# A change to a kernel

A Trainium2 kernel in Tile. Each change is traced through the code before it is run; then its result is given, and at the end why.

## The inputs

From the reference program:

~~~python
D_MODEL = 1024
BATCH = 1
SEQ = 256
DEPTH = 2
MIX_WIDTH = D_MODEL // 2
RET_HEADS = 4
RET_V_DIM = MIX_WIDTH // RET_HEADS
RET_QK_DIM = RET_V_DIM // 2
RET_CHUNK = 128
SC_WIDTH = MIX_WIDTH
SC_KERNEL = 3
CF_WIDTH = MIX_WIDTH
CF_KERNEL = 31
N_BRANCH = 3
D_FF = int(round(8 * D_MODEL / 3 / 256)) * 256
FFN_KERNEL = 3
ROPE_BASE = 10000.0
EPS = 1e-6
IN_SIZES = [RET_HEADS * RET_QK_DIM, RET_HEADS * RET_QK_DIM, MIX_WIDTH, MIX_WIDTH,
            SC_WIDTH, SC_WIDTH, SC_WIDTH, CF_WIDTH, CF_WIDTH, N_BRANCH * D_MODEL]
IN_WIDTH = sum(IN_SIZES)
M_HEADS = 4
M_HEAD_DIM = 128
M_WIDTH = M_HEADS * M_HEAD_DIM
M_CONV = 4
M_CHUNK = 128
M_INIT = -1e30
ROPE_DIM = 64
ROPE_THETA = 10000.0
S_HEADS = 8
S_HEAD_DIM = ROPE_DIM
S_WIDTH = S_HEADS * S_HEAD_DIM
S_KV_RANK = 256
IDX_HEADS = 4
IDX_DIM = ROPE_DIM
IDX_TOPK_MAX = 256
S_QBLOCK = 64
DA_HEADS = 4
DA_HEAD_DIM = ROPE_DIM
DA_V_DIM = 2 * DA_HEAD_DIM
DA_WIDTH = DA_HEADS * DA_V_DIM
DA_QBLOCK = 128
BRANCH_WIDTH = 512
def setup_inputs(seed=0):
    out = dict(first_inputs(seed))
    for name, value in second_inputs(seed + 1).items():
        if name != "x":
            out[name + "_2"] = value
    return out
def setup_inputs(seed=0):
    import zlib
    import numpy as np
    out = dict(_drawn_inputs(seed))
    spreads = {}
    factors = {'cf_ln_b': 6.186,
     'norm_mix_g_2': 4.091,
     'b_gate_2': 8.0,
     'mlstm_conv_b_2': 8.0,
     'mlstm_norm_g_2': 8.0,
     'dsa_kv_norm_g_2': 8.0,
     'dsa_q_norm_g_2': 8.0,
     'dsa_k_norm_g_2': 8.0,
     'diff_q_norm_g_2': 8.0,
     'diff_k_norm_g_2': 8.0,
     'diff_out_norm_g_2': 8.0,
     'norm_ffn_g_2': 5.181}
    for name, (base, spread) in spreads.items():
        noise = np.random.default_rng([zlib.crc32(name.encode()), seed]).standard_normal(out[name].shape)
        drawn = base * np.exp(spread * noise) if base else spread * noise
        out[name] = __import__('jax').numpy.asarray(drawn.astype(out[name].dtype))
    for name, factor in factors.items():
        out[name] = (out[name] * factor).astype(out[name].dtype)
    return out
~~~

## The kernel

This version passes the check below. Parts that the changes do not touch are left out, as marked.

~~~python
import math
from contextlib import ExitStack, nullcontext
import numpy as np
import concourse.bass as bass
import concourse.bacc as bacc
import concourse.tile as tile
from concourse import mybir
from concourse._compat import with_exitstack
F32 = mybir.dt.float32
F32R = mybir.dt.float32r
AF = mybir.ActivationFunctionType
OP = mybir.AluOpType
AX = mybir.AxisListType
P = 128
T = 256
D = 1024
KD = D // P
FF = 2816
KF = FF // P
DEPTH = 2
EPS = 1e-6
CB = 8
CW = CB * P
NEG = -1e30
NOKEY = -3.0e38
TAKEN = -3.4e38
# ... lines 27 to 33 left out
_o = 0
for _n, _s in (("mqk", 1024), ("mv", 512), ("mo", 512), ("mif", 8), ("sq", 512), ("ckv", 256),
               ("iq", 256), ("ik", 64), ("iw", 4), ("dq", 512), ("dk", 512), ("dv", 512),
               ("gate", 3072)):
    OFF2[_n] = _o
    _o += _s
WHOLE = (0, 2, 2, 2, 2, 0, 0, 0)
COLUMNS = ((0, 2), (2, 2), (4, 2), (6, 1), (7, 1))
BRANCHES1 = (("g", 1), ("o", 1), ("g", 0), ("o", 0), ("g", 2), ("o", 2))
BRANCHES2 = (("g", 0), ("o", 0), ("g", 2), ("g", 1), ("o", 2), ("o", 1))
def _cols(off, n):
    return np.arange(off, off + n)
def ffn_up(arr, l):
    t = [[_cols(i * P, P), _cols(FF + i * P, P)] for i in range(KF)]
    return [(arr, (l,), "B", KD, c) for c in [t[0] + t[1], t[2] + t[3]] + t[4:]]
def plan():
    jobs = []
    def seg(arr, idx, nk, off, n, step=256):
        for i in range(0, n, step):
            jobs.append((arr, idx, "B", nk, [_cols(off + i + j, P) for j in range(0, step, P)]))
    def last_singly(arr, idx, nk):
        seg(arr, idx, nk, 0, D - 256)
        seg(arr, idx, nk, D - 256, 256, P)
    for l in range(DEPTH):
        seg("w_in", (l,), KD, OFF1["cfb"], 512, 512)
        seg("w_in", (l,), KD, OFF1["cfa"], 512, 512)
        for s, n in (("q", 256), ("k", 256)):
            seg("w_in", (l,), KD, OFF1[s], n)
        jobs.append(("w_in", (l,), "A", KD, _cols(OFF1["v"], 512)))
        for s, n in (("scc", 512), ("scx", 512), ("scb", 512), ("g", 512)):
            seg("w_in", (l,), KD, OFF1[s], n)
        for what, b in BRANCHES1:
            if what == "g":
                seg("w_in", (l,), KD, OFF1["gate"] + b * D, D)
            else:
                seg(("w_ret_out", "w_sc_out", "w_cf_out")[b], (l,), 4, 0, D)
        last_singly("w_o", (l,), KD)
        jobs += ffn_up("w_up", l)
        last_singly("w_down", (l,), KF)
    for l in range(DEPTH):
        w = "w_in_2"
        misc = np.full(P, -1)
        misc[:64] = _cols(OFF2["ik"], 64)
        misc[64:72] = _cols(OFF2["mif"], 8)
        misc[72:76] = _cols(OFF2["iw"], 4)
        jobs.append((w, (l,), "B", KD, [_cols(OFF2[s] + j, P) for s in ("iq", "ckv") for j in (0, P)]))
        seg(w, (l,), KD, OFF2["mqk"], 512, 512)
        jobs.append((w, (l,), "B", KD, [misc]))
        seg(w, (l,), KD, OFF2["mqk"] + 512, 512)
        jobs.append((w, (l,), "A", KD, _cols(OFF2["mv"], 512)))
        seg(w, (l,), KD, OFF2["mo"], 512)
        seg(w, (l,), KD, OFF2["dq"], 512)
        seg(w, (l,), KD, OFF2["dk"], 512)
        jobs.append((w, (l,), "A", KD, _cols(OFF2["dv"], 512)))
        seg("dsa_w_kv_up_2", (l,), 2, 0, 512)
        jobs.append(("dsa_w_kv_up_2", (l,), "A", 2, _cols(512, 512)))
        seg(w, (l,), KD, OFF2["sq"], 512)
        for what, b in BRANCHES2:
            if what == "g":
                seg(w, (l,), KD, OFF2["gate"] + b * D, D)
            else:
                seg("w_branch_2", (l, b), 4, 0, D)
        seg("w_out_2", (l,), KD, 0, D)
        jobs += ffn_up("w_gate_up_2", l)
        if l + 1 < DEPTH:
            seg("w_down_2", (l,), KF, 0, D)
        else:
            last_singly("w_down_2", (l,), KF)
    return jobs
# ... lines 103 to 129 left out
def n_chunks():
    n = 0
    for _, _, kind, nk, cols in plan():
        n += nk * (len(cols) if kind == "B" else 4)
    return -(-n // CB)
def _fm(v):
    return np.ascontiguousarray(np.asarray(v, np.float32).reshape(-1, P).T)
def _rows4(v):
    out = np.zeros((P, 1), np.float32)
    out[:len(v), 0] = v
    return out
def pack_params(inputs=None):
    off, parts = {}, []
    pos = 0
    def add(name, n, f):
        nonlocal pos
        off[name] = (pos, n)
        pos += n
        if inputs is not None:
            a = f()
            assert a.shape == (P, n), (name, a.shape, n)
            parts.append(a)
# ... lines 152 to 160 left out
    for l in range(DEPTH):
# ... lines 162 to 173 left out
        add(("b_f", l), 1, lambda: _rows4(np.asarray(g["mlstm_gate_b_2"][l])[4:]))
    return off, pos, (np.concatenate(parts, axis=1) if parts else None)
def make_consts():
    off, parts = {}, []
    pos = 0
    def add(name, a):
        nonlocal pos
        a = np.asarray(a, np.float32)
        if a.shape[0] < P:
            a = np.concatenate([a, np.zeros((P - a.shape[0],) + a.shape[1:], np.float32)])
        a = a.reshape(P, -1)
        off[name] = (pos, a.shape[1])
        pos += a.shape[1]
        parts.append(a)
    add("ident", np.eye(P))
    inv = (np.float32(1.0) / np.power(np.float32(10000.0), np.arange(0, 64, 2, dtype=np.float32) / np.float32(64))).astype(np.float32)
# ... lines 190 to 192 left out
    add("cos", np.tile(cos, (4, 1)))
# ... lines 194 to 214 left out
    add("sel", sel)
    return off, pos, np.concatenate(parts, axis=1)
def make_decay():
    dec = np.zeros((P, 4, 384))
    m = np.arange(P)[:, None]
    n = np.arange(T)[None, :]
    for h in range(4):
        gam = np.float64(np.float32(1.0) - np.float32(2.0) ** np.float32(-5.0 - h))
        d = np.where(n >= m, gam ** np.maximum(n - m, 0), 0.0) * 0.125
        dec[:, h, :256] = d
        dec[:, h, 256:] = d[:, :P]
    return dec.reshape(P, 4 * 384).astype(np.float32)
def whole_chunks():
    out, n, i = set(), 0, 0
    for _, _, kind, nk, cols in plan():
        if kind == "B" and len(cols) == 4:
            out.update(range(n // CB, n // CB + WHOLE[i // 2]))
            i += 1
        n += nk * (len(cols) if kind == "B" else 4)
    return out
class Weights:
    RAW = 4
    BUF = 4
    def __init__(self, g, stream):
        self.g, self.stream = g, stream
        self.n = stream.shape[0]
        self.raw, self.parts = {}, {}
        self.loaded = self.conv = 0
        self.cur = 0
        self.whole = whole_chunks()
        self.first = False
    def cuts(self, c):
        return [slice(0, CW // 2), slice(CW // 2, CW)] if c == 0 else [slice(0, CW)]
    def load_to(self, c):
        nc = self.g.nc
        while self.loaded < min(c, self.n):
            r = self.g.wpool.tile([P, CW], F32, name="wraw", tag="wraw", bufs=self.RAW)
            for h in self.cuts(self.loaded):
                nc.sync.dma_start(r[:, h], self.stream[self.loaded][:, h])
            self.raw[self.loaded] = r
            self.loaded += 1
    def ensure(self, nblk):
        nc = self.g.nc
        while self.conv * CB < nblk and self.conv < self.n:
            c = self.conv
            r = self.raw.pop(c)
            if c in self.whole:
                self.parts[c] = (r,)
                self.conv += 1
                self.load_to(self.conv + self.RAW)
                continue
            h = self.g.wpool.tile([P, CW], F32R, name="whi", tag="whi", bufs=self.BUF)
            lo = self.g.wpool.tile([P, CW], F32R, name="wlo", tag="wlo", bufs=self.BUF)
            with self.g.tc.high_priority() if self.first else nullcontext():
                for s in self.cuts(c):
                    with self.g.behind("act"):
                        nc.scalar.activation(h[:, s], r[:, s], AF.Copy)
                    with self.g.behind("dve"):
                        self.g.tt(lo[:, s], r[:, s], h[:, s].bitcast(F32), OP.subtract)
            self.parts[c] = (h, lo)
            self.conv += 1
            self.load_to(self.conv + self.RAW)
    def ahead(self):
        self.ensure((self.cur // CB + self.BUF - 1) * CB + 1)
    def take(self, n=1):
        c, b = divmod(self.cur, CB)
        assert b + n <= CB
        self.cur += n
        s = slice(b * P, (b + n) * P)
        return [y[:, s] for y in self.parts[c]]
class Gen:
    SLACK = 4000
    def __init__(self, ctx, tc, aps):
# ... lines 288 to 290 left out
        PS = bass.MemoryType.PSUM
        self.wpool = ctx.enter_context(tc.tile_pool(name="weights", bufs=1))
        self.cpool = ctx.enter_context(tc.tile_pool(name="consts", bufs=1))
        self.xpool = ctx.enter_context(tc.tile_pool(name="state", bufs=1))
        self.dram = ctx.enter_context(tc.tile_pool(name="dram", bufs=1, space=bass.MemoryType.DRAM))
        self.psum = ctx.enter_context(tc.tile_pool(name="psum", bufs=1, space=PS))
        self.jobs = iter(plan())
        self.wholes = iter(WHOLE)
        self.tasks, self.later = [], []
        self.pe = self.dve = 0
        self.t_x = [None]
        self.urgent = {}
        self.idle = None
        self.x = self.xpool.tile([P, KD, T], F32, name="x")
        xin = aps["x"].rearrange("p (k t) -> p k t", k=KD)
        self.coff, nco, _ = make_consts()
        self.cst = self.cpool.tile([P, nco], F32, name="cst")
        self.poff, npr, _ = pack_params()
        self.prm = self.cpool.tile([P, npr], F32, name="prm")
        self.g0 = self.cpool.tile([P, KD], F32, name="g0")
        o = self.poff["norm_mix_pre", 0][0]
        nc.scalar.dma_start(self.g0, aps["params"][:, o:o + KD])
        self.ones = self.cpool.tile([P, T], F32, name="ones")
        nc.vector.memset(self.ones, 1.0)
        self.eps = self.cpool.tile([P, 1], F32, name="eps")
        nc.vector.memset(self.eps, EPS)
        self.warm = self.cpool.tile([P, 1], F32, name="warm")
# ... lines 318 to 324 left out
    def c(self, name):
        o, n = self.coff[name]
        return self.cst[:, o:o + n]
    def p(self, name, l, i=0, n=1):
        o, m = self.poff[(name, l)]
        assert i + n <= m
        return self.prm[:, o + i:o + i + n]
    def sp(self, name="sp"):
        return self.psum.tile([P, 512], F32, name=name, tag="sp", bufs=4)
    def acc(self):
        return self.psum.tile([P, 512], F32, name="acc", tag="acc", bufs=4)
    def mm(self, out, lhsT, rhs, start=True, stop=True, **kw):
        self.pe += math.prod(rhs.shape[1:]) * (0.42 if rhs.dtype == F32R else 1.68)
        return self.nc.tensor.matmul(out, lhsT, rhs, start=start, stop=stop, **kw)
    def tr(self, out, in_):
        k = in_.shape[0]
        self.pe += 110
        return self.nc.tensor.transpose(out, in_, self.c("ident")[:k, :k])
    def busy(self, ap, per=1.04):
        self.dve += math.prod(ap.shape[1:]) * per + 70
    def tt(self, out, a, b, op):
        self.busy(out)
        self.recent = self.nc.vector.tensor_tensor(out=out, in0=a, in1=b, op=op)
        return self.recent
    def stt(self, out, a, s, b, op0, op1):
        self.busy(out, 1.27)
        return self.nc.vector.scalar_tensor_tensor(out, a, s, b, op0=op0, op1=op1)
    def ts(self, out, a, s1, s2, op0, op1=None):
        self.busy(out, 0.8)
        if s2 is None:
            return self.nc.vector.tensor_scalar(out, a, s1, None, op0=op0)
        return self.nc.vector.tensor_scalar(out, a, s1, s2, op0=op0, op1=op1)
    def copy(self, out, a):
        self.busy(out)
        return self.nc.vector.tensor_copy(out, a)
    def recip(self, out, a):
        self.busy(out, 6.25)
        return self.nc.vector.reciprocal(out, a)
    def reduce(self, out, a, op):
        self.busy(a)
        return self.nc.vector.tensor_reduce(out, a, axis=AX.X, op=op)
    def scan(self, out, a, b, init, op0, op1):
        self.busy(out)
        return self.nc.vector.tensor_tensor_scan(out, a, b, init, op0=op0, op1=op1)
    def act(self, out, in_, f, **kw):
        return self.nc.scalar.activation(out, in_, f, **kw)
    def split(self, hi, lo, src):
        self.act(hi, src, AF.Copy)
        self.tt(lo, src, hi.bitcast(F32), OP.subtract)
    def behind(self, engine):
        ins = self.urgent.get(engine)
        return self.tc.issue_after(ins.ins) if ins is not None else nullcontext()
    def spawn(self, gen, late=False):
        task = [gen]
        if late:
            self.later.append(task)
        else:
            self.tasks.append(task)
        return task
    def _step(self, task):
        try:
            next(task[0])
        except StopIteration:
            task[0] = None
            for tasks in (self.tasks, self.later):
                if task in tasks:
                    tasks.remove(task)
    def side(self):
        self.dve = max(self.dve, self.pe - self.SLACK)
        for task in self.tasks + self.later:
            if self.dve > self.pe + self.SLACK:
                break
            if task[0] is not None:
                self._step(task)
    def finish(self, needs):
        for task in needs:
            while task[0] is not None:
                self._step(task)
        self.pe = max(self.pe, self.dve - self.SLACK)
    def job(self, evac, mov, needs=(), scale=None, last=False, spare=None):
        self.finish(needs)
        _, _, kind, nk, cols = next(self.jobs)
        W = self.W
        if kind == "B":
            n = len(cols)
            accs = [self.acc() for _ in range(-(-n // 2))]
            if self.idle is not None:
                with self.tc.issue_after(self.idle.ins):
                    for _ in range(3):
                        self.mm(accs[0][:, :T], self.ones[:, :P], self.ones[:, :T])
                self.idle = None
            for k in range(nk):
                xs = mov(k)
                for t in range(n):
                    if W.cur % CB == 0 and not (last and k + CB >= nk):
                        W.ahead()
                    ws = W.take()
                    o = accs[t // 2][:, (t % 2) * T:(t % 2 + 1) * T]
                    todo = [(0, 0), (0, 1), (1, 0)] if len(ws) == 2 else [(0, 0)]
                    for j, (a, b) in enumerate(todo):
                        self.mm(o, ws[a], xs[b], start=j == 0 and k == 0 and t % 2 == 0,
                                stop=k == nk - 1 and j + 1 == len(todo), skip_group_check=True)
                if k % 4 == 2:
                    if not (last and k + CB >= nk):
                        W.ahead()
                    self.side()
            if scale is not None:
                m = n * T if n < 2 else 2 * T
                for i, a in enumerate(accs):
                    d = spare("dfr")
                    v = lambda y: y[:, :m].rearrange("p (k t) -> p k t", t=T)
                    self.tt(v(d), v(a), self.bc(scale, m // T), OP.mult)
                    accs[i] = d
            evac(accs[0] if n <= 2 else accs)
        else:
            accs = [self.acc(), self.acc()]
            for k in range(nk):
                if k % 2 == 0:
                    W.ahead()
                wh, wl = W.take(4)
                xh, xl = mov(k)
                for t in range(2):
                    s = slice(t * P, (t + 1) * P)
                    self.mm(accs[t], xh[:, s], wh, start=k == 0, stop=False)
                    self.mm(accs[t], xh[:, s], wl, start=False, stop=False)
                    self.mm(accs[t], xl[:, s], wh, start=False, stop=k == nk - 1)
                if k in (2, 6):
                    self.side()
            evac(accs)
    def swap(self, out, src):
        for b in range(0, P, 32):
            self.nc.gpsimd.dma_start(out[b:b + 32], src[b ^ 32:(b ^ 32) + 32])
    def rows(self, r):
        d = self.dram.tile(list(r.shape), F32, name="rows", tag="rows", bufs=4)
        self.nc.gpsimd.dma_start(d, r)
        return d
    def spread(self, out, row):
        self.nc.sync.dma_start(out, row.to_broadcast(list(out.shape)))
    def lam_setup(self):
        nc = self.nc
        self.nlam = self.cpool.tile([P, 2], F32, name="nlam")
        with self.tc.tile_pool(name="lam", bufs=1) as pool:
            self._lam(pool)
    def _lam(self, pool):
        nc = self.nc
        lt = pool.tile([1, 2, 2, 2, 64], F32, name="lt")
        nc.sync.dma_start(lt.rearrange("p a b c d -> p (a b c d)"), self.aps["lam"])
        pr = pool.tile([1, 2, 2, 64], F32, name="lpr")
        self.tt(pr, lt[:, :, :, 0, :], lt[:, :, :, 1, :], OP.mult)
        sm = pool.tile([1, 4], F32, name="lsm")
        self.reduce(sm, pr.rearrange("p a b d -> p (a b) d"), OP.add)
        ex = pool.tile([1, 4], F32, name="lex")
        self.act(ex, sm, AF.Exp)
        nl = pool.tile([1, 2], F32, name="lnl")
# ... lines 479 to 482 left out
        ps = self.sp()
        self.mm(ps[:, 0:2], self.ones[0:1, 0:P], nl)
        self.copy(self.nlam, ps[:, 0:2])
    def new_h(self):
        h = self.xpool.tile([P, KD, T], F32R, name="hh", tag="hh")
        l = self.xpool.tile([P, KD, T], F32R, name="hl", tag="hl")
        return h, l
    def rstd(self, pool, ps, scale, name):
        n, m = ps.shape
        r = pool.tile([P, T], F32, name=name, tag="rstd", bufs=2)[:n, :m]
        self.act(r, ps, AF.Sqrt, scale=scale, bias=self.eps[:n, :])
        self.recip(r, r)
        return r
    def sumsq(self, out, last, fold):
        ps = self.sp()[:, :T]
        n = 0
        while n < KD:
            src = yield
            m = src.shape[1] // T
            sq = self.xpool.tile([P, 512], F32, name="sqt", tag="sqt", bufs=3)
            self.act(sq[:, :m * T], src, AF.Square)
            if n == 0:
                acc = sq
            elif n < last:
                self.tt(acc[:, :m * T], acc[:, :m * T], sq[:, :m * T], OP.add)
            if n == 4:
                self.act(self.warm, sq[:, 0:1], AF.Sqrt)
            n += m
            if n == last:
                if fold:
                    self.tt(acc[:, :T], acc[:, :T], acc[:, T:], OP.add)
                for t in range(1 if fold else 2):
                    self.mm(ps, self.ones[:, :P], acc[:, t * T:(t + 1) * T], start=t == 0,
                            stop=n == KD and (fold or t == 1))
            elif n > last:
                for t in range(m):
                    self.last_sum = self.mm(ps, self.ones[:, :P], sq[:, t * T:(t + 1) * T], start=False,
                                            stop=n == KD and t == m - 1)
        out.append(ps)
        yield
    def start_sum(self, last, fold):
        out = []
        g = self.sumsq(out, last, fold)
        next(g)
        return g, out
    def start_norm(self, g, l, folded):
        parts = [self.xpool.tile([P, 4, T], F32R, name="yh", tag=tag, bufs=2)
                 for tag in ("yh", "yh", "yl", "yl")]
        whole = next(self.wholes)
        self.nrm = (g, l, parts, self.start_sum(folded, True), whole)
    def feed(self, i, first=False):
        g, l, parts, (gen, _), whole = self.nrm
        for k in (2 * i, 2 * i + 1):
            h, lo = parts[k // 4][:, k % 4], parts[2 + k // 4][:, k % 4]
            w = self.g0[:, k:k + 1] if first else self.p(g, l, k)
            if i < whole:
                if i:
                    self.act(h.bitcast(F32), self.x[:, k], AF.Identity, scale=w)
                continue
            self.act(h, self.x[:, k], AF.Identity, scale=w)
            self.urgent["dve"] = self.stt(lo, self.x[:, k], w, h.bitcast(F32), OP.mult, OP.subtract)
        gen.send(self.x[:, 2 * i:2 * i + 2].rearrange("p k t -> p (k t)"))
    def end_norm(self, sd=None):
        g, l, parts, (_, out), nw = self.nrm
        if sd is None:
            r = self.rstd(self.xpool, out[0], 1.0 / D, "r")
        else:
            r = self.xpool.tile([P, T], F32, name="r", tag="rstd", bufs=2)
            with self.behind("dve"):
                self.stt(r, sd, EPS, sd, OP.mult, OP.mult)
            self.stt(r, out[0], 1.0 / D, r, OP.mult, OP.add)
            self.act(r, r, AF.Sqrt)
            self.recip(r, r)
        hh, hl = self.new_h()
        def whole(spare):
            two = lambda a, i: a[:, 2 * i:2 * i + 2].rearrange("p k t -> p (k t)")
            ys = []
            for i in range(KD // 2 + 1):
                if i < KD // 2:
                    y = spare("yn")
                    for t in range(2):
                        k = 2 * i + t
                        self.stt(y[:, t * T:(t + 1) * T], self.x[:, k], self.p(g, l, k), r, OP.mult, OP.mult)
                    self.act(two(hh, i), y, AF.Copy)
                    ys.append(y)
                if i:
                    self.tt(two(hl, i - 1), ys[i - 1], two(hh, i - 1).bitcast(F32), OP.subtract)
            if sd is not None:
                self.t_x = [self.unscale(sd)]
        def first(k):
            h, lo = (y[:, k % 4] for y in parts[k // 4::2])
            return (h.bitcast(F32),) if k < 2 * nw else (h, lo)
        return first, r, whole, lambda k: (hh[:, k], hl[:, k])
    def bc(self, r, n):
        return r[:, None, :].to_broadcast([P, n, r.shape[1]])
    def branches(self, order, bufs, pool, mov, gate_load, needs, ys, done):
        self.later.append(self.t_x)
        gates, n = {}, -1
        for what, b in order:
            if what == "g":
                gates[b] = []
                for i in range(4):
                    gt = pool.tile([P, 512], F32, name="gate", tag="gate", bufs=bufs)
                    gates[b].append(gt)
                    self.job(gate_load(gt, b, i), mov)
                continue
            n += 1
            self.finish(needs[b])
            if n == 0:
                mg = self.xpool.tile([P, 4, 512], F32, name="mg", tag="mg")
            if n == 2:
                hh, hl = self.new_h()
            yh, yl = ys[b]
            for i in range(4):
                def evac(a, i=i, n=n, gt=gates[b][i]):
                    self.stt(gt if n else mg[:, i], gt, 1.0, a, OP.add, OP.mult)
                    if n:
                        self.tt(mg[:, i], mg[:, i], gt, OP.add)
                    if n == 2:
                        h, lo = (y[:, 2 * i:2 * i + 2].rearrange("p k t -> p (k t)") for y in (hh, hl))
                        self.act(h, mg[:, i], AF.Copy, scale=0.5)
                        self.stt(lo, mg[:, i], 0.5, h.bitcast(F32), OP.mult, OP.subtract)
                self.job(evac, lambda k: (yh[:, k], yl[:, k]))
            done.add(b)
        return hh, hl
    def post_norm(self, zg, sums, gpre, l):
        self.finish([self.t_x])
        sd = self.xpool.tile([P, T], F32, name="sd1", tag="sd1")
        self.idle = self.last_sum
        self.start_norm(gpre, l, 4)
        w = [self.p(gpre, l, t) for t in range(2)]
        h = [self.nrm[2][0][:, t].bitcast(F32) for t in range(2)]
        for t in range(2):
            self.act(h[t], zg[:, t], AF.Identity, scale=w[t])
        self.urgent["act"] = self.act(sd, sums[0], AF.Sqrt, scale=1.0 / D, bias=self.eps)
        for i in range(4):
            z, xs = zg[:, 2 * i:2 * i + 2], self.x[:, 2 * i:2 * i + 2]
            if i:
# ... lines 621 to 630 left out
    def unscale(self, sd):
        r = self.xpool.tile([P, T], F32, name="r1", tag="rstd", bufs=2)
        with self.tc.issue_after(self.recent.ins):
            self.recip(r, sd)
        yield
        for i in range(4):
            xs = self.x[:, 2 * i:2 * i + 2]
            with self.tc.issue_after(self.recent.ins):
                self.tt(xs, xs, self.bc(r, 2), OP.mult)
            yield
    def out_proj(self, mov, g, l):
        zg = self.xpool.tile([P, KD, T], F32, name="zg", tag="mg")
        gen, sums = self.start_sum(6, True)
        for i, n in COLUMNS:
            def evac(acc, i=i, n=n):
                gen.send(acc[:, :n * T])
                for t in range(n):
                    self.act(zg[:, i + t], acc[:, t * T:(t + 1) * T], AF.Identity,
                             scale=self.p(g, l, i + t))
            self.job(evac, mov, last=i == 7)
        return zg, sums
    def first_mix(self, l, norm):
        dmov, rs, whole, mov = norm
        nc = self.nc
        with ExitStack() as st:
            pool = st.enter_context(self.tc.tile_pool(name=f"mix1_{l}", bufs=1))
            tl = lambda shape, name, **kw: pool.tile(shape, F32, name=name, **kw)
# ... lines 658 to 660 left out
            def new_y(b):
                while b not in ys and len(ys) > 1 and list(ys)[-2] not in done:
                    yield
                if b in ys:
                    return
                ys[b] = (self.xpool.tile([P, 4, T], F32R, name="yh", tag="yh", bufs=2),
                         self.xpool.tile([P, 4, T], F32R, name="yl", tag="yl", bufs=2))
            def tmp(name="tmp"):
                return tl([P, 512], name, tag="tmp", bufs=4)
            def pair(name):
                return tl([P, 512], name, tag="pair", bufs=4)
# ... lines 672 to 674 left out
            def sig_evac(accs):
                for i in range(2):
                    self.act(sig[i], accs[i], AF.Sigmoid)
            self.job(sig_evac, dmov, scale=rs, spare=tmp)
            whole(tmp)
            def glu_evac(accs):
                for i in range(2):
                    self.tt(glu[:, 2 * i:2 * i + 2, 30:], accs[i].rearrange("p (k t) -> p k t", k=2),
                            sig[i].rearrange("p (k t) -> p k t", k=2), OP.mult)
            self.job(glu_evac, dmov, scale=rs, spare=tmp)
            c = tl([P, 4, T], "c")
            def cf():
                def tap(j, t):
                    return glu[:, t, 30 - j:30 - j + T], self.p("cf_w", l, (30 - j) * 4 + t)
                for j in range(31):
                    if j % 2 == 1:
                        m = tl([P, 4, T], "tap", tag="tap", bufs=2)
                        for t in range(4):
                            src, w = tap(j, t)
                            self.act(m[:, t], src, AF.Identity, scale=w)
                        self.tt(c, c, m, OP.add)
                    else:
                        for t in range(4):
# ... lines 698 to 700 left out
                            else:
                                self.stt(c[:, t], src, w, c[:, t], OP.mult, OP.add)
                    if True:
                        yield
                yield
                ps = self.sp()
                for t in range(4):
                    self.mm(ps[:, :T], self.ones[:, :P], c[:, t], start=t == 0, stop=t == 3)
                mu = tmp("mu")[:, :T]
                self.act(mu, ps[:, :T], AF.Copy, scale=1.0 / 512)
# ... lines 711 to 735 left out
            def v_evac(accs):
                for i in range(2):
                    a = accs[i].rearrange("p (h d) -> p h d", h=4)
                    s = tl([P, 4], "vs", tag="vs", bufs=2)
                    self.reduce(s, a, OP.add)
                    self.ts(s, s, 1.0 / P, None, OP.mult)
                    self.tt(vc[i], a, s[:, :, None].to_broadcast([P, 4, P]), OP.subtract)
# ... lines 743 to 774 left out
                def conv(i=i):
                    for t in range(2):
                        w = lambda j: self.p("sc_w", l, j * 4 + 2 * i + t)
                        s, o = scc[i][:, t * T:(t + 1) * T], u[i][:, t * T:(t + 1) * T]
                        self.ts(o, s, w(2), None, OP.mult)
                        self.stt(o[:, 1:], s[:, :T - 1], w(1), o[:, 1:], OP.mult, OP.add)
                        self.stt(o[:, 2:], s[:, :T - 2], w(0), o[:, 2:], OP.mult, OP.add)
                    yield
# ... lines 783 to 786 left out
            for i in range(2):
                self.job(lambda a, i=i: self.tt(u[i], a, u[i], OP.mult), mov, needs=[tu[i]])
                def spl(i=i):
                    h, lo = (y[:, 2 * i:2 * i + 2].rearrange("p k t -> p (k t)") for y in ys[1])
                    self.split(h, lo, u[i])
                    yield
                tsp.append(self.spawn(spl()))
            for i in range(2):
                self.job(lambda a, i=i: self.act(sg[i], a, AF.Silu), mov)
            def ret_b():
                og, sqs = [], []
                for i in range(2):
                    ps = self.sp()
                    for j in range(2):
                        h = 2 * i + j
                        o = ps[:, j * T:(j + 1) * T]
                        self.mm(o, vc[0][:, h], self.S[h][:, :T], start=True, stop=False)
                        self.mm(o[:, P:], vc[1][:, h], self.S[h][:, T:], start=False, stop=True)
                    sq = pair("osq")
                    self.act(sq, ps, AF.Square)
# ... lines 807 to 811 left out
                for h in range(4):
                    self.mm(ps[0:4, :T], st4[:, h], sqs[h // 2][:, (h % 2) * T:(h % 2 + 1) * T],
                            start=h == 0, stop=h == 3)
                r = self.rows(self.rstd(self.xpool, ps[0:4, :T], 1.0, "rr"))
                yield
                for i in range(2):
# ... lines 818 to 821 left out
                    if i == 0:
                        yield from new_y(0)
                    h, lo = (y[:, 2 * i:2 * i + 2].rearrange("p k t -> p (k t)") for y in ys[0])
                    self.split(h, lo, sg[i])
                    yield
            self.finish([t_ra])
            t_rb = self.spawn(ret_b())
            needs = {1: tsp, 0: [t_rb], 2: [t_cf]}
            def gate_load(gt, b, i):
                return lambda a: self.act(gt, a, AF.Tanh, scale=0.5)
            hh, hl = self.branches(BRANCHES1, 4, pool, mov, gate_load, needs, ys, done)
        return lambda k: (hh[:, k], hl[:, k])
    def ffn(self, l, norm, first):
        dmov, rs, whole, mov = norm
        with ExitStack() as st:
            pool = st.enter_context(self.tc.tile_pool(name=f"ffn{int(first)}_{l}", bufs=1))
            fh = pool.tile([P, KF, T], F32R, name="fh")
            fl = pool.tile([P, KF, T], F32R, name="fl")
            self.W.first = first
            def spare(name):
                return pool.tile([P, 512], F32, name=name, tag=name, bufs=4 if name == "dfr" else 2)
            for i in range(1, KF):
                def evac(a, i=i):
                    if isinstance(a, list):
                        for j in range(2):
                            evac(a[j], i - 1 + j)
                        return
                    s = pool.tile([P, T], F32, name="sil", tag="sil", bufs=3)
                    f = pool.tile([P, T], F32, name="f", tag="f", bufs=3)
                    if first:
                        up = pool.tile([P, 512], F32, name="up", tag="up", bufs=3)
                        if i > 3:
                            z = pool.tile([P, 512], F32, name="z", tag="z", bufs=6)
                            self.act(z, a, AF.Copy)
                            a = z
                        w = lambda t, j: self.p("ffn_w", l, j * 2 * KF + t * KF + i)
                        if i < 8:
                            m = pool.tile([P, 512], F32, name="tap", tag="tap", bufs=2)
                        for t in range(2):
                            o, z = up[:, t * T:(t + 1) * T], a[:, t * T:(t + 1) * T]
                            self.act(o, z, AF.Identity, scale=w(t, 2))
                            if i < 8:
                                self.act(m[:, t * T + 1:(t + 1) * T], z[:, :T - 1], AF.Identity, scale=w(t, 1))
                            else:
                                self.stt(o[:, 1:], z[:, :T - 1], w(t, 1), o[:, 1:], OP.mult, OP.add)
                            self.stt(o[:, 2:], z[:, :T - 2], w(t, 0), o[:, 2:], OP.mult, OP.add)
                        if i < 8:
                            o, m = (y.rearrange("p (k t) -> p k t", k=2)[:, :, 1:] for y in (up, m))
                            self.tt(o, o, m, OP.add)
                        a = up
                    self.act(s, a[:, :T], AF.Silu)
                    self.tt(f, a[:, T:], s, OP.mult)
                    self.split(fh[:, i], fl[:, i], f)
                if i == 2:
                    continue
                if i < 4:
                    self.job(evac, dmov, scale=rs, spare=spare)
                else:
                    self.job(evac, mov)
                if i == 1:
                    whole(spare)
            self.later.append(self.t_x)
            self.W.first = False
            fm = lambda k: (fh[:, k], fl[:, k])
            if first:
                return self.out_proj(fm, "norm_ffn_post", l)
            return self.residual(fm, "norm_mix_2" if l + 1 < DEPTH else None, l + 1)
    def residual(self, mov, gpre, l):
        self.finish([self.t_x])
        last = gpre is None
        if not last:
            self.start_norm(gpre, l, 6)
        for i, n in COLUMNS if last else COLUMNS[:3] + ((6, 2),):
            def evac(acc, i=i, n=n):
                xs = self.x[:, i:i + n].rearrange("p k t -> p (k t)")
                self.tt(xs, xs, acc[:, :n * T], OP.add)
                if last:
                    self.nc.sync.dma_start(self.aps["out"][:, T * i:T * (i + n)], xs)
                else:
                    self.feed(i // 2)
            self.job(evac, mov)
        if not last:
            return self.end_norm()
    def second_mix(self, l, norm):
        dmov, rs, whole, mov = norm
        nc = self.nc
        with ExitStack() as st:
            pool = st.enter_context(self.tc.tile_pool(name=f"mix2_{l}", bufs=1))
            tl = lambda shape, name, **kw: pool.tile(shape, F32, name=name, **kw)
# ... lines 911 to 913 left out
            def tmp(name="tmp"):
                return tl([P, 512], name, tag="tmp", bufs=4)
            ys, done = {}, set()
            def new_y(b):
                while b not in ys and len(ys) > 1 and list(ys)[-2] not in done:
                    yield
                if b in ys:
                    return
                ys[b] = (self.xpool.tile([P, 4, T], F32R, name="yh", tag="yh", bufs=2),
                         self.xpool.tile([P, 4, T], F32R, name="yl", tag="yl", bufs=2))
            early = st.enter_context(ExitStack())
            epool = early.enter_context(self.tc.tile_pool(name=f"mix2e_{l}", bufs=1))
            el = lambda shape, name, **kw: epool.tile(shape, F32, name=name, **kw)
            def spare(name):
                return tl([P, 512], name, tag="pt" if name == "dfr" else "yt", bufs=3)
            def rope(o):
                t1 = tmp()
                self.swap(t1, o)
                self.tt(v3(o), v3(o), cosb, OP.mult)
                self.tt(v3(t1), v3(t1), sinb, OP.mult)
                self.tt(o, o, t1, OP.add)
# ... lines 935 to 994 left out
            ckh = pool.tile([P, 2, T], F32R, name="ckh")
            ckl = pool.tile([P, 2, T], F32R, name="ckl")
            ck, cks = (tl([P, 512], "prob", tag="prob", bufs=4) for _ in range(2))
            def ck_evac(a):
                self.act(cks, a, AF.Square)
                for t in range(2):
                    self.act(ck[:, t * T:(t + 1) * T], a[:, t * T:(t + 1) * T], AF.Identity,
                             scale=self.p("kv_g", l, t))
            def ckv():
                ps = self.sp()
                for t in range(2):
                    self.mm(ps[:, :T], self.ones[:, :P], cks[:, t * T:(t + 1) * T], start=t == 0, stop=t == 1)
                r = self.rstd(self.xpool, ps[:, :T], 1.0 / T, "rck")
                yield
                self.tt(v3(ck), v3(ck), self.bc(r, 2), OP.mult)
                self.split(ckh.rearrange("p k t -> p (k t)"), ckl.rearrange("p k t -> p (k t)"), ck)
            def evac(accs):
                self.act(iq, accs[0], AF.Copy)
                ck_evac(accs[1])
# ... lines 1014 to 1016 left out
            def q_load(dst, sqs, g):
                def evac(a):
                    self.act(dst, a, AF.Identity, scale=self.p(g, l))
                    self.act(sqs, a, AF.Square)
                return evac
# ... lines 1022 to 1055 left out
            def qk_bufs(nm):
                return ([tl([P, 512], f"{nm}{i}") for i in range(2)],
                        [self.xpool.tile([P, 512], F32, name="sqt", tag="sqt", bufs=3) for _ in range(2)])
            mqk4 = self.xpool.tile([P, 4, 512], F32, name="mqk", tag="mg")
            mqk = [mqk4[:, i] for i in range(4)]
            def qk_conv(a, i):
                o = mqk[i]
                for t in range(2):
                    w = lambda j: self.p("mc_w", l, j * 8 + 2 * i + t)
                    ot, z = o[:, t * T:(t + 1) * T], a[:, t * T:(t + 1) * T]
                    self.act(ot, z, AF.Identity, scale=w(3), bias=self.p("mc_b", l, 2 * i + t))
                    for j in range(1, 4):
                        self.stt(ot[:, j:], z[:, :T - j], w(3 - j), ot[:, j:], OP.mult, OP.add)
                self.act(o, o, AF.Silu)
# ... lines 1070 to 1077 left out
            def mv_evac(accs):
                for i in range(2):
                    self.act(mv[i][:, :, 0:P], accs[i].rearrange("p (h d) -> p h d", h=4), AF.Copy)
# ... lines 1081 to 1107 left out
            def mo_load(i):
                def evac(a):
                    self.act(mo[i], a, AF.Tanh, scale=0.5)
                    nc.gpsimd.tensor_scalar(mo[i], mo[i], 0.5, 0.5, op0=OP.mult, op1=OP.add)
                return evac
            def mlstm(Wm, ytok):
# ... lines 1114 to 1137 left out
                for t in range(2):
# ... lines 1139 to 1177 left out
                    if t == 0:
                        yield
            def softmax_group(q, k, rq, t, grp, bias, p, sums):
                half, tiles = grp
                n, ng, b = P * (t + 1), len(tiles), half * 64
# ... lines 1183 to 1201 left out
            def transposed(p):
                ps = self.sp()
                for j in range(4):
                    self.tr(ps[:, j * P:(j + 1) * P], p[:, j * P:(j + 1) * P])
                pt = tl([P, 512], "pt", tag="pt", bufs=3)
                self.act(pt, ps, AF.Copy)
                return pt
            def weighted(ps, pt, t, ng, val, dim):
                for j in range(ng):
                    o = ps[:, j * dim:(j + 1) * dim]
                    for s in range(t + 1):
                        b = j * (t + 1) + s
                        self.mm(o, pt[:, b * P:(b + 1) * P], val(s, j), start=s == 0, stop=s == t)
            def groups(t):
                return [(b, [0, 1, 2, 3]) for b in range(2)] if t == 0 else \
                       [(b, [i, i + 1]) for i in (0, 2) for b in range(2)]
            def ahead(q, k, rq, t, bias):
                old = None
                for grp in groups(t) + [None]:
                    new = None
                    if grp:
                        new = (grp, tl([P, 512], "prob", tag="prob", bufs=4),
                               tl([P, 4], "sums", tag="sums", bufs=4)[:, :len(grp[1])])
                        softmax_group(q, k, rq, t, grp, bias, *new[1:])
                    if old:
                        yield old
                    old = new
            def dsa():
                def store(t, yt):
                    ps = self.sp()
                    for j in range(4):
                        self.tr(ps[:, j * P:(j + 1) * P], yt[:, j * P:(j + 1) * P])
                    s = slice(t * P, (t + 1) * P)
                    yh, yl = ys[1][0][:, :, s], ys[1][1][:, :, s]
                    self.act(yh, v3(ps, 4), AF.Copy)
                    self.tt(yl, v3(ps, 4), yh.bitcast(F32), OP.subtract)
# ... lines 1238 to 1247 left out
                        def val(s, j):
                            h = 2 * tiles[j] + half
                            return sv[s][:, h * 64:(h + 1) * 64]
# ... lines 1251 to 1262 left out
            def diff(l=l):
                init = 0.8 - 0.6 * math.exp(-0.3 * l)
                for t in range(2):
# ... lines 1266 to 1301 left out
                    y = tmp("yd")
                    self.act(y, ps, AF.Identity, scale=self.p("do_g", l))
                    self.split(ys[2][0][:, :, s], ys[2][1][:, :, s], v3(y, 4))
                    if t == 0:
# ... lines 1306 to 1308 left out
            self.finish([t_ix])
            early.close()
            late = st.enter_context(self.tc.tile_pool(name=f"mix2l_{l}", bufs=1))
            Wm = [late.tile([P, 384], F32, name=f"Wm{h}") for h in range(4)]
# ... lines 1313 to 1324 left out
            def v_load(dst):
                def evac(accs):
                    for i in range(2):
                        self.act(dst[i], accs[i], AF.Copy)
                return evac
# ... lines 1330 to 1348 left out
            def gate_load(gt, b, i):
                def evac(a):
                    for t in range(2):
                        j = 8 * b + 2 * i + t
                        self.act(gt[:, t * T:(t + 1) * T], a[:, t * T:(t + 1) * T], AF.Tanh, scale=0.5,
                                 bias=hb[:, j:j + 1])
                return evac
            needs = {1: [t_b], 0: [t_a], 2: [t_c]}
            hh, hl = self.branches(BRANCHES2, 6, pool, mov, gate_load, needs, ys, done)
        return lambda k: (hh[:, k], hl[:, k])
    def run(self):
        self.start_norm("norm_mix_pre", 0, 4)
        for i in range(4):
            self.feed(i, True)
            self.W.ensure(min(i + 1, 3) * CB)
        norm = self.end_norm()
        self.lam_setup()
        for l in range(DEPTH):
            mov = self.first_mix(l, norm)
            norm = self.post_norm(*self.out_proj(mov, "norm_mix_post", l), "norm_ffn_pre", l)
            z = self.ffn(l, norm, True)
            nxt = ("norm_mix_pre", l + 1) if l + 1 < DEPTH else ("norm_mix_2", 0)
            norm = self.post_norm(*z, *nxt)
        for l in range(DEPTH):
            mov = self.second_mix(l, norm)
            norm = self.residual(mov, "norm_ffn_2", l)
            norm = self.ffn(l, norm, False)
@with_exitstack
def kernel_body(ctx, tc, **aps):
    Gen(ctx, tc, aps).run()
def kernel(**inputs):
# ... lines 1380 to 1388 left out
    }
    nc = bacc.Bacc("TRN2", target_bir_lowering=False, num_devices=1)
    aps = {k: nc.dram_tensor(k, a.shape, mybir.dt.from_np(a.dtype), kind="ExternalInput").ap()
           for k, a in arrays.items()}
    aps["out"] = nc.dram_tensor("out_0_dram", (P, KD * T), F32, kind="ExternalOutput").ap()
    with tile.TileContext(nc, schedule_with_timeline_sim=True) as tc:
        kernel_body(tc, **aps)
    r = run_bass_kernel_spmd(nc, [arrays], core_ids=[0])
# ... lines 1397 to 1399 left out
~~~

## The check

Each version is built for the chip and then run in the instruction-level simulator with its race detector on. The run must end, and the outputs must be finite and agree with the reference within bounds. A version can fail by a data race, a semaphore race, a deadlock, NaN or inf, wrong values, a read of memory that it has not written, or a refusal by the build. The simulator fills memory that was never written with NaN and refuses most reads of bytes that still belong to an earlier tile. Tile gives a tile its slot at its first write; tiles of one tag take their slots in the order in which the code first writes them, while other ready work may be reordered; a deadlock over slots is found when the kernel is built.

## Change 1, to the kernel above

~~~diff
--- before.py
+++ after.py
@@ -37,7 +37,7 @@
                ("gate", 3072)):
     OFF2[_n] = _o
     _o += _s
-WHOLE = (0, 2, 2, 2, 2, 0, 0, 0)
+WHOLE = (1, 2, 3, 4)
 COLUMNS = ((0, 2), (2, 2), (4, 2), (6, 1), (7, 1))
 BRANCHES1 = (("g", 1), ("o", 1), ("g", 0), ("o", 0), ("g", 2), ("o", 2))
 BRANCHES2 = (("g", 0), ("o", 0), ("g", 2), ("g", 1), ("o", 2), ("o", 1))
@@ -228,7 +228,8 @@
     out, n, i = set(), 0, 0
     for _, _, kind, nk, cols in plan():
         if kind == "B" and len(cols) == 4:
-            out.update(range(n // CB, n // CB + WHOLE[i // 2]))
+            if i // 2 in WHOLE:
+                out.add(n // CB)
             i += 1
         n += nk * (len(cols) if kind == "B" else 4)
     return out
@@ -295,7 +296,7 @@
         self.dram = ctx.enter_context(tc.tile_pool(name="dram", bufs=1, space=bass.MemoryType.DRAM))
         self.psum = ctx.enter_context(tc.tile_pool(name="psum", bufs=1, space=PS))
         self.jobs = iter(plan())
-        self.wholes = iter(WHOLE)
+        self.norms = 0
         self.tasks, self.later = [], []
         self.pe = self.dve = 0
         self.t_x = [None]
@@ -493,7 +494,7 @@
         self.act(r, ps, AF.Sqrt, scale=scale, bias=self.eps[:n, :])
         self.recip(r, r)
         return r
-    def sumsq(self, out, last, fold):
+    def sumsq(self, out, last):
         ps = self.sp()[:, :T]
         n = 0
         while n < KD:
@@ -509,41 +510,40 @@
                 self.act(self.warm, sq[:, 0:1], AF.Sqrt)
             n += m
             if n == last:
-                if fold:
-                    self.tt(acc[:, :T], acc[:, :T], acc[:, T:], OP.add)
-                for t in range(1 if fold else 2):
-                    self.mm(ps, self.ones[:, :P], acc[:, t * T:(t + 1) * T], start=t == 0,
-                            stop=n == KD and (fold or t == 1))
+                self.tt(acc[:, :T], acc[:, :T], acc[:, T:], OP.add)
+                self.mm(ps, self.ones[:, :P], acc[:, :T], stop=False)
             elif n > last:
                 for t in range(m):
                     self.last_sum = self.mm(ps, self.ones[:, :P], sq[:, t * T:(t + 1) * T], start=False,
                                             stop=n == KD and t == m - 1)
         out.append(ps)
         yield
-    def start_sum(self, last, fold):
+    def start_sum(self, last):
         out = []
-        g = self.sumsq(out, last, fold)
+        g = self.sumsq(out, last)
         next(g)
         return g, out
-    def start_norm(self, g, l, folded):
+    def start_norm(self, g, l, folded=4):
         parts = [self.xpool.tile([P, 4, T], F32R, name="yh", tag=tag, bufs=2)
                  for tag in ("yh", "yh", "yl", "yl")]
-        whole = next(self.wholes)
-        self.nrm = (g, l, parts, self.start_sum(folded, True), whole)
+        raw = None
+        if self.norms in WHOLE:
+            raw = self.xpool.tile([P, 512], F32, name="yw", tag="sqt", bufs=3)
+            raw = raw.rearrange("p (k t) -> p k t", k=2)
+        self.norms += 1
+        self.nrm = (g, l, parts, self.start_sum(folded), raw)
     def feed(self, i, first=False):
-        g, l, parts, (gen, _), whole = self.nrm
+        g, l, parts, (gen, _), raw = self.nrm
         for k in (2 * i, 2 * i + 1):
             h, lo = parts[k // 4][:, k % 4], parts[2 + k // 4][:, k % 4]
+            if raw is not None and i == 0:
+                continue
             w = self.g0[:, k:k + 1] if first else self.p(g, l, k)
-            if i < whole:
-                if i:
-                    self.act(h.bitcast(F32), self.x[:, k], AF.Identity, scale=w)
-                continue
             self.act(h, self.x[:, k], AF.Identity, scale=w)
             self.urgent["dve"] = self.stt(lo, self.x[:, k], w, h.bitcast(F32), OP.mult, OP.subtract)
         gen.send(self.x[:, 2 * i:2 * i + 2].rearrange("p k t -> p (k t)"))
     def end_norm(self, sd=None):
-        g, l, parts, (_, out), nw = self.nrm
+        g, l, parts, (_, out), raw = self.nrm
         if sd is None:
             r = self.rstd(self.xpool, out[0], 1.0 / D, "r")
         else:
@@ -570,8 +570,9 @@
             if sd is not None:
                 self.t_x = [self.unscale(sd)]
         def first(k):
-            h, lo = (y[:, k % 4] for y in parts[k // 4::2])
-            return (h.bitcast(F32),) if k < 2 * nw else (h, lo)
+            if raw is not None and k < 2:
+                return raw[:, k],
+            return tuple(y[:, k % 4] for y in parts[k // 4::2])
         return first, r, whole, lambda k: (hh[:, k], hl[:, k])
     def bc(self, r, n):
         return r[:, None, :].to_broadcast([P, n, r.shape[1]])
@@ -609,9 +610,9 @@
         self.finish([self.t_x])
         sd = self.xpool.tile([P, T], F32, name="sd1", tag="sd1")
         self.idle = self.last_sum
-        self.start_norm(gpre, l, 4)
+        self.start_norm(gpre, l)
         w = [self.p(gpre, l, t) for t in range(2)]
-        h = [self.nrm[2][0][:, t].bitcast(F32) for t in range(2)]
+        h = [self.nrm[-1][:, t] for t in range(2)]
         for t in range(2):
             self.act(h[t], zg[:, t], AF.Identity, scale=w[t])
         self.urgent["act"] = self.act(sd, sums[0], AF.Sqrt, scale=1.0 / D, bias=self.eps)
@@ -640,7 +641,7 @@
             yield
     def out_proj(self, mov, g, l):
         zg = self.xpool.tile([P, KD, T], F32, name="zg", tag="mg")
-        gen, sums = self.start_sum(6, True)
+        gen, sums = self.start_sum(6)
         for i, n in COLUMNS:
             def evac(acc, i=i, n=n):
                 gen.send(acc[:, :n * T])
@@ -855,17 +856,18 @@
                             self.act(z, a, AF.Copy)
                             a = z
                         w = lambda t, j: self.p("ffn_w", l, j * 2 * KF + t * KF + i)
-                        if i < 8:
+                        early = i < 8
+                        if early:
                             m = pool.tile([P, 512], F32, name="tap", tag="tap", bufs=2)
                         for t in range(2):
                             o, z = up[:, t * T:(t + 1) * T], a[:, t * T:(t + 1) * T]
                             self.act(o, z, AF.Identity, scale=w(t, 2))
-                            if i < 8:
+                            if early:
                                 self.act(m[:, t * T + 1:(t + 1) * T], z[:, :T - 1], AF.Identity, scale=w(t, 1))
                             else:
                                 self.stt(o[:, 1:], z[:, :T - 1], w(t, 1), o[:, 1:], OP.mult, OP.add)
                             self.stt(o[:, 2:], z[:, :T - 2], w(t, 0), o[:, 2:], OP.mult, OP.add)
-                        if i < 8:
+                        if early:
                             o, m = (y.rearrange("p (k t) -> p k t", k=2)[:, :, 1:] for y in (up, m))
                             self.tt(o, o, m, OP.add)
                         a = up
@@ -1357,7 +1359,7 @@
             hh, hl = self.branches(BRANCHES2, 6, pool, mov, gate_load, needs, ys, done)
         return lambda k: (hh[:, k], hl[:, k])
     def run(self):
-        self.start_norm("norm_mix_pre", 0, 4)
+        self.start_norm("norm_mix_pre", 0)
         for i in range(4):
             self.feed(i, True)
             self.W.ensure(min(i + 1, 3) * CB)
~~~

### Trace

1. Hunks in the diff's order.
- `WHOLE` becomes the tuple of norm numbers (1, 2, 3, 4), no longer a count per norm.
- `whole_chunks` marks one weight chunk per four-column job of those norms, where it marked two.
- `self.wholes` gives way to the counter `self.norms`.
- `sumsq`, `start_sum` and their callers lose `fold`; the PSUM tile of tag `sp` is the same.
- `start_norm` makes `raw`, F32 [P, 512], tag `sqt`, bufs 3, for norms 1 to 4.
- `feed` skips k = 0, 1 when `raw` exists and splits all the rest.
- `first(k)` returns `raw[:, k]` for k < 2.
- `post_norm` writes `h[t]` into `raw`.
- `ffn` names `i < 8` as `early`. `run` drops an argument.

2. Numbering of norms. `run` calls `start_norm` once (0). `post_norm` then runs four times: after out_proj and after ffn for l = 0 (1, 2), and the same for l = 1 (3, 4). The `residual` calls follow: norm 5 (`norm_ffn_2`, 0), norm 6 (`norm_mix_2`, 1), norm 7 (`norm_ffn_2`, 1). The last ffn has `gpre is None`. Is `self.nrm[-1]` ever None in `post_norm`? It runs exactly for 1 to 4, all in `WHOLE`, and the last tuple member is `raw`. No None is indexed.

3. Do the marked chunks match the single operands? Four-column B jobs in `plan()`: per first layer cfb, cfa, then two from `ffn_up`; per second layer iq/ckv, the first mqk, then two from `ffn_up`. So `i // 2` counts 0 to 7 in norm order. A chunk holds CB = 8 blocks, and a job takes 4 per k, so its first chunk covers k = 0, 1.
Alignment: job sizes before are 64, 32, 16 or 8 blocks, and w_down gives 3·44 + 2·22 = 176 = 22·8 (or 4·44 = 176), so `n // CB` is exact. Since the next chunk starts at k = 2, `take()` gives a pair there and `first(2)` gives a pair.
At k = 0: ws is `(r,)`, todo is `[(0, 0)]`, xs is `(raw[:, 0],)`. At k = 2 and k = 7: todo has three entries and both members exist. In norm 0, `raw` is None and no chunk is marked; 5 to 7 likewise. The printed jobs in first_mix and ffn use `dmov` for both; the calls in second_mix are left out, but they were required to return one operand for k = 0 before too.

4. Operand legality. `raw` is F32 in SBUF, and the unsplit weight is `wraw`, F32; both operands of that matmul are F32, as with `h.bitcast(F32)` earlier. The view [P, 2, T] indexed by k is [P, T]. Splitting k = 2, 3 writes `h` F32R and `lo` F32R in the way k = 4 to 7 already did. ScalarE and VectorE may write SBUF. Legal.

5. Who writes bytes before they are read? `raw[:, t]`, t = 0, 1: `self.act(h[t], zg[:, t], ...)` covers both halves. The completion with x sits in partly left-out lines of `post_norm`; those lines are untouched by the diff and act on `h[t]` as named there. For k = 2, 3 the bytes come from `feed(1)`: `self.act(h, ...)` and `stt(lo, ...)`. `parts[0][:, 0:2]` and `parts[2][:, 0:2]` stay unwritten; `first` never reaches them, since k < 2 returns `raw`. `parts[2]` previously was never written in these norms and now takes a `yl` slot; there are two `yl` tiles against bufs 2, the same as in norm 0 or 5. Later `new_y` tiles of that tag wait for release by the two `dmov` jobs, and those jobs do not need `ys`.

6. The central question: tag `sqt` has three slots and `raw` now occupies one through both `dmov` jobs. Does the sum starve? Norm 1: first writes in order are raw (slot A), then feed(0)'s square = acc (B), feed(1)'s square (C). At n = 4 = last: `acc += sq` frees C, the fold and the `mm(ps, ones, acc)` free B. That square's addition, at entry n = 2, takes the `elif n < last` branch. feed(2): a square into C, read by the warm Sqrt and two matmuls; feed(3): a square into B. The sum needs only two slots beside `raw`, and none of these releases depends on the jobs.
Would it also survive if slots were handed out strictly in rotation? Then feed(2)'s square would wait for A, which is released by job 2 at k = 1. Those matmuls need `raw`, two free `acc` banks (bufs 4, job 1 holds two) and weight chunk c+4, none of which needs the sum. A cycle does not follow from data there; but release-based allocation at first write makes that case moot.

7. Other `sqt` users. `out_proj` writes five squares (2, 2, 2, 1, 1 columns) before `start_norm`, with last = 6: acc is alive through n = 6, and two slots rotate. `raw` of that moment is not yet written, and the previous `raw` was released by the jobs long before. `qk_bufs` in second_mix makes two; even with `raw` alive that is three. Their first writes come in evacuations of later jobs as far as printed. Norms 5 and 6 use last = 6 without `raw`, so three slots as before; norm 7 is the same.

8. Does dropping `fold` change PSUM flags? Every former caller passed True. For last 4 or 6, `n == KD` was false, so stop was False; start was True at t = 0, and `mm` defaults `start=True`. Later matmuls use start False and the final one stops at n = 8. Identical instructions; `self.last_sum` is still set from them.

9. Weights ring. Chunk c+1 of each such job now goes through `whi`/`wlo`. `ahead()` prepares up to `cur // CB + 3`, four chunks at most, against BUF = 4. A whole chunk keeps its `wraw` slot until the PE reads it, and `load_to(conv + RAW)` waits there; earlier two adjacent chunks did so, now one. Pressure on that tag drops. `raw.pop(c)` finds c loaded since `load_to(self.conv + self.RAW)` ran ahead.
The added conversion sits under `behind("act")` / `behind("dve")`, edges to instructions already traced. `feed(1)` now sets `urgent["dve"]` one pair earlier; its stt needs only x, the parameter and `h`, so no backward edge appears.

10. Lifetime of `raw` against reuse: Tile tracks its readers (both jobs) and orders the next first write of that slot after them, whichever engine issues it. `pack_weights` is left out; whether it looks at `WHOLE` cannot be seen, and the verdict does not rest on it.

11. Values. k = 2, 3 now use three F32R products (hi·hi, hi·lo, lo·hi), which is what k = 4 to 7 and norm 0 use. The dropped lo·lo term is the same tiny one. `early` has the same value as `i < 8`, and `evac(a[j], i - 1 + j)` recomputes it on each call. No space grows: no new tag or larger tile.

12. Weighing. No fault was found. The riskiest new access is `raw` in the `sqt` ring, held across the whole sum; it is closed by the `elif n < last` addition and the `n == last` branch, which together release both other slots before feed(2) and feed(3) need them. Remaining risk lies in left-out lines of `post_norm` and `pack_weights`, and in a shifted schedule. The forecast is that the version passes.

Verdict before the run: it passes the check (chance of passing: 88 in 100).

### Result

The version passed the check.

## Why change 1 passed

A near version was refused by the build:

~~~text
AssertionError: matmul: lhsT has dtype dt.float32r and rhs dt.float32; when either input is float32 or float32r both must have the same dtype (the compiler back end fails NEFF generation with NCC_IBIR034 "Mixing of 32-bit and non-32-bit Matmult inputs not supported"); tensor_copy one operand into a tile of the other's dtype
  line 1371, in run: z = self.ffn(l, norm, True)
  line 880, in ffn: self.job(evac, dmov, scale=rs, spare=spare)
  line 426, in job: self.mm(o, ws[a], xs[b], start=j == 0 and k == 0 and t % 2 == 0,
  line 339, in mm: return self.nc.tensor.matmul(out, lhsT, rhs, start=start, stop=stop, **kw)
~~~

From that version to this one:

~~~diff
--- before.py
+++ after.py
@@ -229,5 +229,5 @@
     for _, _, kind, nk, cols in plan():
         if kind == "B" and len(cols) == 4:
-            if i % 2 == 0 and i // 2 in WHOLE:
+            if i // 2 in WHOLE:
                 out.add(n // CB)
             i += 1
~~~

The easiest place to break is the agreement between `raw`, which is F32, and the weight chunk it meets. In norms 1 to 4, `first(k)` returns `raw[:, k]` for k < 2 in every job that uses `dmov`, and two four-column jobs use each such norm. Both jobs must therefore find their first chunk unsplit. `if i // 2 in WHOLE: out.add(n // CB)` marks both, because `i` advances once per four-column job and two jobs share each `i // 2`. A chunk has 8 blocks and a job takes 4 per k, so the marked chunk covers exactly k = 0 and 1. From k = 2 on, `take()` and `first` both give F32R pairs.

The near version added `i % 2 == 0`, so only the first job of each norm was marked. In the second, `ensure` split the first chunk into F32R `h` and `lo`. `self.mm(o, ws[a], xs[b], ...)` then paired an F32R `lhsT` with the F32 `raw`. That is the message's "lhsT has dtype dt.float32r and rhs dt.float32", raised in `ffn`. The rule that both dtypes must match comes from the message. The job is likely the second, i = 3, since the message does not name it.

`raw` also holds one of three `sqt` slots, and the sum needs only the other two, since both have had their last read by the end of the `n == last` branch, before feed(2).

On a chip. No chip run of this version is shown, and a pass in the simulator leaves that open.

The trace in hindsight. Steps 3 and 4 decided it: each `dmov` job of norms 1 to 4 meets `raw` with an unsplit F32 chunk at k = 0 and 1.

Step 3 is false where it says "job sizes before are 64, 32, 16 or 8 blocks". No job before one has 64. `seg("dsa_w_kv_up_2", (l,), 2, 0, 512)` makes two jobs of 4, and w_down jobs have 44 or 22. The two jobs of 4 sum to 8 and w_down sums to 176, so the alignment holds.

Steps 3, 5 and 7 leaned on left-out lines of `second_mix` and `post_norm`, and step 10 left `pack_weights` open. The pass settles those doubts for the simulated schedule. The strict rotation case in step 6 was not run.

To carry over. When a change moves some matmul operands between an unsplit F32 form and a split F32R form, check for every job that reads them, the second as well as the first, that the weight chunk at the same k has the same form.
